# A change to a kernel

A Trainium2 kernel in Tile for eight cores. Each change is traced through the code before it is run; then its result is given, and at the end why.

## The inputs

From the reference program:

~~~python
D_MODEL = 1024
BATCH = 1
SEQ = 256
DEPTH = 2
DEC_BATCH = 1
DEC_SEQ = 1024
PAST_LEN = 512
GRID_W = 64
D_MIX = 2 * D_MODEL
A_INNER = D_MIX // 2
A_HEAD_DIM = 64
A_HEADS = A_INNER // A_HEAD_DIM
A_GROUPS = 4
A_HPG = A_HEADS // A_GROUPS
A_D_STATE = 128
A_GN = A_GROUPS * A_D_STATE
A_CONV = 4
A_CONV_CH = A_INNER + 2 * A_GN
A_CHUNK = 128
A_IN = A_INNER + A_CONV_CH + 2 * A_HEADS
B_CH = D_MIX // 2
B_CONV = 31
B_IN = 3 * B_CH
L0_IN = A_IN + B_IN
L0_OUT = A_INNER + B_CH
C_WIDTH = D_MIX
C_GROUPS = 16
C_GROUP_DIM = C_WIDTH // C_GROUPS
C_CHUNK = 128
L1_IN = 3 * C_WIDTH
ALPHA = (2 * DEPTH) ** 0.25
BETA = (8 * DEPTH) ** -0.25
LN_EPS = 1e-5
RMS_EPS = 1e-5
POS_BASE = 10000.0
kernel_name = "hybrid_ssd_conformer_gmlp_diffusion_step"
_first_inputs = setup_float32
_narrow_inputs = setup_float32
~~~

The reference program's inputs, by name, type and shape, before any split over the cores:

~~~text
x_prompt: bfloat16 [1, 256, 1024]
x_sample: bfloat16 [1, 1024, 1024]
state_ssd_fwd_l0: bfloat16 [1, 16, 64, 128]
state_ssd_bwd_l0: bfloat16 [1, 16, 64, 128]
c: bfloat16 [1, 1024]
c_ctx: bfloat16 [1024]
ada_w_l0: bfloat16 [1024, 3072]
ada_b_l0: bfloat16 [3072]
w_in_l0: bfloat16 [1024, 6176]
a_conv_w_l0: bfloat16 [4, 2048]
a_conv_b_l0: bfloat16 [2048]
a_dt_bias_f_l0: bfloat16 [16]
a_dt_bias_b_l0: bfloat16 [16]
a_log_f_l0: bfloat16 [16]
a_log_b_l0: bfloat16 [16]
a_d_l0: bfloat16 [16]
a_norm_w_l0: bfloat16 [1024]
b_conv_w_l0: bfloat16 [31, 1024]
b_conv_b_l0: bfloat16 [1024]
b_ln_g_l0: bfloat16 [1024]
b_ln_b_l0: bfloat16 [1024]
w_out_l0: bfloat16 [2048, 1024]
ln_g_l0: bfloat16 [1024]
ln_b_l0: bfloat16 [1024]
ada_w_l1: bfloat16 [1024, 3072]
ada_b_l1: bfloat16 [3072]
w_in_l1: bfloat16 [1024, 6144]
c_ln_g_l1: bfloat16 [2048]
c_ln_b_l1: bfloat16 [2048]
c_ws_l1: bfloat16 [16, 128, 128]
c_bs_l1: bfloat16 [16, 128]
w_out_l1: bfloat16 [2048, 1024]
ln_g_l1: bfloat16 [1024]
ln_b_l1: bfloat16 [1024]
~~~

## The kernel

This version passes the check below. Parts that the changes do not touch are left out, as marked.

~~~python
import numpy as np
# ... lines 2 to 7 stand in the diff
OP = mybir.AluOpType
RG = [list(range(8))]
ALPHA = 4.0 ** 0.25
EPS = 1e-5
CORES = ("core_a", "core_b", "hbm")
def input_shard_spec():
    return {
        "ada_w_l0": (None, CORES),
        "ada_w_l1": (None, CORES),
        "ada_b_l0": (CORES,),
        "ada_b_l1": (CORES,),
        "state_ssd_fwd_l0": (None, CORES, None, None),
        "state_ssd_bwd_l0": (None, CORES, None, None),
# ... lines 21 to 28 left out
def _bf(a):
    import jax.numpy as jnp
    return np.asarray(jnp.asarray(a, dtype=jnp.float32).astype(jnp.bfloat16))
def _consts():
# ... lines 33 to 35 left out
    le = (i[:, None] <= i[None, :])
    ge = (i[:, None] >= i[None, :])
    eye = (i[:, None] == i[None, :])
    masks = np.concatenate([gt, lt, le, ge, eye], axis=1).astype(np.float32)
# ... lines 40 to 50 left out
def kernel(tc, ins, outs):
    nc = tc.nc
    ins = {k: v[:] for k, v in ins.items()}
    outs = [o[:] for o in outs]
    pid = nc.partition_id()
# ... lines 56 to 58 left out
    def after(inst, *prev, sync=True):
        cls = mybir.DependencyClass.Sync if sync else mybir.DependencyClass.NoSync
        for p in prev:
            if p is not None:
                tc.add_manual_dep(inst.ins, p.ins.name, mybir.DependencyInfo(cls, mybir.DependencyReason.DATA), reason="order")
    def W(name, cols, w):
        return ins[name].rearrange("(k p) n -> p k n", p=128)[:, :, cols:cols + w]
    from contextlib import ExitStack
    es = ExitStack()
    with es:
        cp = es.enter_context(tc.sbuf_pool(name="const", bufs=1))
        pp = es.enter_context(tc.psum_pool(name="ps", bufs=1))
        sp = es.enter_context(tc.sbuf_pool(name="small", bufs=2))
        t1 = es.enter_context(tc.sbuf_pool(name="tok", bufs=1))
        wop = es.enter_context(tc.sbuf_pool(name="wo", bufs=1, side="right"))
        def ps(tag="mm", shape=(128, 512), dt=F32, bufs=3):
            return pp.tile(list(shape), dt, name=tag, tag=tag, bufs=bufs)
# ... lines 76 to 82 left out
        adab = [cp.tile([1, 384], BF, name=f"adab{l}") for l in range(2)]
        crow = cp.tile([16, 128], BF, name="crow")
        masks = cp.tile([128, 5, 128], BF, name="masks")
        M_GT, M_LT, M_LE, M_GE, EYE = (masks[:, m, :] for m in range(5))
        pos = ap.tile([80, 2048], BF, name="pos")
        w0 = xp.tile([128, 8, 900], BF, name="w0")
        wsrc = ins["w_in_l0"].rearrange("(k p) n -> p k n", p=128)
        bcol = pid // 2
        offs = [3104 + pid * 128, 4128 + pid * 128, 5152 + pid * 128, 1024 + pid * 128,
                2048 + bcol * 128, 2560 + bcol * 128, pid * 128]
        def load_w0(m, eng):
            eng.dma_start(out=w0[:, :, 128 * m:128 * m + 128], in_=wsrc[:, :, bass.ds(offs[m], 128)])
        xpr = ins["x_prompt"].rearrange("o (c p) n -> p (o c) n", p=128)
        xsa = ins["x_sample"].rearrange("o (c p) n -> p (o c) n", p=128)
        xtg = [ap.tile([128, n, 1024], BF, name=f"xtok{i}") for i, n in enumerate((2, 4, 4))]
        q_ = nc.sync
        q_.dma_start(out=adaw[0][:], in_=ins["ada_w_l0"].rearrange("(k p) n -> p k n", p=128))
        nc.scalar.dma_start(out=crow[0:8, :], in_=ins["c_ctx"].rearrange("(k p) -> k p", p=128))
        nc.scalar.dma_start(out=crow[8:16, :], in_=ins["c"].rearrange("o (k p) -> (o k) p", p=128))
        nc.scalar.dma_start(out=masks[:], in_=masks_d[:, :].rearrange("p (m f) -> p m f", m=5))
        nc.scalar.dma_start(out=adab[0][:], in_=ins["ada_b_l0"].rearrange("(o n) -> o n", o=1))
        q_.dma_start(out=xtg[0][:], in_=xpr)
        load_w0(3, q_)
        ones = cp.tile([128, 128], BF, name="ones")
        nc.vector.memset(ones[:], 1.0)
        vr = cp.tile([128, 128], BF, name="vr")
        nc.vector.memset(vr[:], 0.0)
        wbr = cp.tile([32, 128], BF, name="wbr")
        nc.vector.memset(wbr[:], 0.0)
        hrow = cp.tile([1, 10], BF, name="hrow")
        brow = cp.tile([1, 256], BF, name="brow")
        st_in = l0.tile([128, 2, 128], BF, name="st_in")
        cofs = [pid * 128, 1024 + bcol * 128, 1536 + bcol * 128]
        small = []
        for j, nm in enumerate(("a_dt_bias_f_l0", "a_dt_bias_b_l0", "a_log_f_l0", "a_log_b_l0", "a_d_l0")):
            small.append((hrow[:, 2 * j:2 * j + 2], ins[nm].rearrange("(o n) -> o n", o=1)))
        for j in range(3):
            small.append((vr[32 + 4 * j:36 + 4 * j, :], ins["a_conv_w_l0"][:, bass.ds(cofs[j], 128)]))
            small.append((vr[44 + j:45 + j, :], ins["a_conv_b_l0"][bass.ds(cofs[j], 128)].rearrange("(o n) -> o n", o=1)))
        for j in range(2):
            small.append((brow[:, 128 * j:128 * j + 128], ins["a_conv_b_l0"][bass.ds(cofs[j], 128)].rearrange("(o n) -> o n", o=1)))
        small.append((vr[47:48, :], ins["b_conv_b_l0"].rearrange("(o n) -> o n", o=1)))
        for j, nm in enumerate(("b_ln_g_l0", "b_ln_b_l0", "a_norm_w_l0", "ln_g_l0", "ln_b_l0", "ln_g_l1", "ln_b_l1")):
            small.append((vr[48 + 8 * j:56 + 8 * j, :], ins[nm].rearrange("(k p) -> k p", p=128)))
        small.append((vr[104:120, :], ins["c_ln_g_l1"].rearrange("(k p) -> k p", p=128)))
        for k4 in range(8):
            nj = 4 if k4 < 7 else 3
            small.append((wbr[4 * k4:4 * k4 + 4, 0:32 * nj].rearrange("q (j c) -> q j c", c=32),
                          ins["b_conv_w_l0"][4 * k4:4 * k4 + nj, :].rearrange("j (q c) -> q j c", c=32)))
# ... lines 132 to 160 left out
        o1024 = cp.tile([128, 128], BF, name="o1024")
# ... lines 162 to 164 left out
        zrow = cp.tile([1, 512], BF, name="zrow")
# ... lines 166 to 172 left out
        def adaln(l):
            pa = ps("pcs", (128, 6), bufs=2)
# ... lines 175 to 181 left out
            with tc.collective(replica_groups=RG, stream="s0", shared_outs=[al[:]], sems=1) as cc:
                inc = cc.remote_dma_broadcast_einops(al[:], mine[:], remote_sem=cc.sems[0], repeat="R p f -> S p R f")
                cc.wait_inc(cc.sems[0], inc, acquire=[al[:]])
# ... lines 185 to 191 left out
        def evac(out, in_):
            nev[0] += 1
            if nev[0] % 2:
                return nc.vector.tensor_copy(out, in_)
            return nc.scalar.activation(out, in_, ACT.Copy)
        sh0, sc0, ga0 = ada0
        TB = ((0, 256), (256, 512), (768, 512))
        def xT(gi):
            t0, n = TB[gi]
            if t0 == 0:
# ... lines 202 to 207 left out
                for k in range(8):
                    nc.vector.tensor_scalar(hT[:, k, 0:256], hT[:, k, 0:256], sc0[:, k, 0:1], sh0[:, k, 0:1], OP.mult, OP.add)
                return
            for k in range(8):
                p = ps()
                nc.tensor.matmul(p[:], pos[:, 128 * k:128 * k + 128], pos[:, 1024 + t0 - 256:1024 + t0 + 256], start=True, stop=True, skip_group_check=True)
                for q in range(n // 128):
                    nc.tensor.matmul(p[:, 128 * q:128 * q + 128], xtg[gi][:, q, 128 * k:128 * k + 128], EYE,
                                     start=False, stop=True, skip_group_check=True)
                if k % 2:
                    nc.vector.tensor_scalar(hT[:, k, t0:t0 + n], p[:], sc0[:, k, 1:2], sh0[:, k, 1:2], OP.mult, OP.add)
                else:
                    nc.scalar.activation(hT[:, k, t0:t0 + n], p[:], ACT.Identity, scale=sc0[:, k, 1:2], bias=sh0[:, k, 1:2])
        xT(0)
        pv = ps("pcs", (128, 160), BF, bufs=2)
        nc.tensor.transpose(pv[:, 0:128], vr[:], EYE)
        nc.tensor.transpose(pv[:, 128:160], wbr[:], EYE[0:32, 0:32])
        vc = cp.tile([128, 160], F32, name="vc")
        nc.vector.tensor_copy(vc[:], pv[:])
        ph = ps("pcs", (128, 10), bufs=2)
        nc.tensor.matmul(ph[:], ones[0:1, :], hrow[:], start=True, stop=True)
        hb = cp.tile([128, 10], F32, name="hb")
        nc.vector.tensor_copy(hb[:], ph[:])
        dga = xp.tile([128, 12, 128], BF, name="dga")
        for k in range(12):
            nc.gpsimd.tensor_scalar(dga[:, k, :], EYE, vc[:, 32 + k:33 + k], None, OP.mult)
        dI = l0.tile([128, 2, 128], BF, name="dI")
        for h in range(2):
            nc.gpsimd.tensor_scalar(dI[:, h, :], EYE, hb[:, 8 + h:9 + h], None, OP.mult)
        q32 = cp.tile([128, 32], BF, name="q32")
        with nc.allow_low_precision("0/1"):
            nc.vector.tensor_reduce(q32[:], EYE.rearrange("p (b t) -> p t b", b=4), mybir.AxisListType.X, OP.add)
        dgb = xp.tile([128, 8, 4, 32], BF, name="dgb")
        wbh = cp.tile([128, 32], BF, name="wbh")
        nc.vector.tensor_scalar(wbh[:], vc[:, 128:160], 0.5, None, OP.mult)
        nc.gpsimd.tensor_tensor(dgb[:].rearrange("p k q c -> p (k q) c"), wbh[:].unsqueeze(2).broadcast_to([128, 32, 32]),
                                q32[:].unsqueeze(1).broadcast_to([128, 32, 32]), OP.mult)
        x0a = t1.tile([128, 8, 160], BF, name="xa", tag="xa", bufs=1)
        def own_tokens():
            for k0 in (0, 4):
                p = ps(shape=(128, 4, 128))
                for k in range(4):
                    cs = slice(128 * (k0 + k), 128 * (k0 + k) + 128)
                    nc.tensor.matmul(p[:, k, :], xo_s[:, cs], EYE, start=True, stop=False)
                    nc.tensor.matmul(p[:, k, :], pos[:, cs], sel_o[:], start=False, stop=True)
                nc.scalar.activation(x0a[:, k0:k0 + 4, 32:160], p[:], ACT.Copy, scale=ALPHA)
            p = ps(shape=(128, 8, 32))
            for k in range(8):
                nc.tensor.matmul(p[:, k, :], xo_p[:, 128 * k:128 * k + 128], EYE[0:32, 0:32], start=True, stop=True)
            nc.scalar.activation(x0a[:, :, 0:32], p[:], ACT.Copy, scale=ALPHA)
        def proj(m, t0, n):
            p = ps()
# ... lines 260 to 272 left out
        pdt = ps("pcs", (128, 10, 4), bufs=2)
# ... lines 274 to 281 left out
        def in_proj(t0, n):
            for j in range(3):
                p = proj(3 + j, t0, n)
                evac(raw[j][:, RO(t0):RO(t0) + n], p[:, 0:n])
            for c in range(t0 // 128, (t0 + n) // 128):
                for k in range(8):
                    nc.tensor.matmul(pdt[:, c, :], hT[:, k, 128 * c:128 * c + 128], w0[:, k, 896:900], start=(k == 0), stop=False)
                nc.tensor.matmul(pdt[:, c, :], ones[0:1, :], hrow[:, 0:4], start=False, stop=True)
        def conv4(t0, n):
            for j in (1, 2):
                p = ps()
# ... lines 293 to 295 left out
                last_silu.append(nc.scalar.activation(bcT[j - 1][:, t0:t0 + n], p[:, 0:n], ACT.Silu, bias=vc[:, 44 + j:45 + j]))
            for cp2 in range(t0 // 256, (t0 + n) // 256):
                p = ps(shape=(128, 2, 256))
                for q in range(2):
                    c = 2 * cp2 + q
                    o = RO(128 * c)
                    for j in range(2):
                        for k in range(4):
                            nc.tensor.matmul(p[:, q, 128 * j:128 * j + 128], raw[j][:, o + k - 2:o + k + 126], dga[:, 4 * j + k, :], start=(k == 0), stop=False)
                        nc.tensor.matmul(p[:, q, 128 * j:128 * j + 128], ones[0:1, :], brow[:, 128 * j:128 * j + 128], start=False, stop=True)
                last_silu.append(nc.scalar.activation(xsB[:, 2 * cp2:2 * cp2 + 2, :], p[:], ACT.Silu))
# ... lines 307 to 315 left out
        after(spl, *last_silu, sync=False)
        aneg = l0.tile([128, 4], F32, name="aneg")
        ae = nc.scalar.activation(aneg[:], hb[:, 4:8], ACT.Exp)
        after(ae, spl, sync=False)
        dta = l0.tile([128, 10, 4], F32, name="dta")
        nc.vector.scalar_tensor_tensor(dta[:], dt[:], -1.0, aneg[:].unsqueeze(1).broadcast_to([128, 10, 4]), OP.mult, OP.mult)
        own_tokens()
        ada1 = adaln(1)
        ada = [ada0, ada1]
        esa.close()
        wo0 = wop.tile([128, 16, 1024], BF, name="wo", tag="wo", bufs=1)
        so0 = ins["w_out_l0"].rearrange("(k p) n -> p k n", p=128)
        so1 = ins["w_out_l1"].rearrange("(k p) n -> p k n", p=128)
        s1 = ins["w_in_l1"].rearrange("(k p) n -> p k n", p=128)
        for q in range(4):
            nc.sync.dma_start(out=wo0[:, 4 * q:4 * q + 4, :], in_=so0[:, 4 * q:4 * q + 4, :])
        for k in range(8):
# ... lines 333 to 338 stand in the diff
        nc.gpsimd.memset(upad[:, 0:16], 0.0)
        nc.gpsimd.memset(upad[:, 272:288], 0.0)
        nc.gpsimd.memset(upad[:, 1312:1332], 0.0)
        gsrc = l0.tile([128, 8, 160], BF, name="gsrc")
        usrc = l0.tile([128, 8, 160], BF, name="usrc")
        uall = l0.tile([128, 8, 160], BF, name="uall")
        gall = l0.tile([128, 8, 160], BF, name="gall")
        sz = l0.tile([128, 1280], BF, name="sz")
        def tanh_of(p, n):
            th = sp.tile([128, 512], BF, name="th")
            after(nc.scalar.activation(th[:, 0:n], p[:, 0:n], ACT.Tanh, scale=0.5), spl, sync=False)
            return th
        def zp(i):
# ... lines 352 to 354 left out
            nc.vector.scalar_tensor_tensor(sz[:, t0:t0 + n], th[:, 0:n], 1.0, p[:, 0:n], OP.add, OP.mult)
        def glu(i):
# ... lines 357 to 359 left out
            nc.vector.scalar_tensor_tensor(upad[:, UO(t0):UO(t0) + n], th[:, 0:n], 1.0, p[:, 0:n], OP.add, OP.mult)
# ... lines 361 to 364 left out
        def conv31(i):
            t0, n = TB[i]
            p = ps()
# ... lines 368 to 371 left out
            nc.scalar.activation(a2a_view(usrc, t0, n), tokv(p[:, 0:n], t0, n), ACT.Identity, bias=vc[:, 47:48])
        def gatep(i):
# ... lines 374 to 376 left out
            nc.vector.scalar_tensor_tensor(a2a_view(gsrc, t0, n), tokv(th[:, 0:n], t0, n), 1.0, tokv(p[:, 0:n], t0, n), OP.add, OP.mult)
        def a2a_u():
            with tc.collective(replica_groups=RG, stream="u", shared_outs=[uall[:], gall[:]], sems=2) as cc:
                for k, (d, s) in enumerate(((uall, usrc), (gall, gsrc))):
                    inc = cc.remote_dma_broadcast_einops(d[:], s[:], remote_sem=cc.sems[k], rearrange="R p S f -> S p R f")
                    cc.wait_inc(cc.sems[k], inc, acquire=[d[:]])
# ... lines 383 to 385 left out
        pst = ps("pcs", (128, 2, 128), BF, bufs=2)
        for d in range(2):
            nc.tensor.transpose(pst[:, d, :], st_in[:, d, :], EYE)
        H, Hb = [None, None], [None, None]
        seen = set()
        def unit(d, c):
            e_col = 127 if d == 0 else 0
            cs = slice(128 * c, 128 * c + 128)
            first, last = {0: (0, 1), 1: (1, 0)}[d], {0: (1, 9), 1: (0, 2)}[d]
            if c == (0, 1)[d]:
                H[d] = Hb[d] = None
            if c == (2, 9)[d]:
                H[d] = S_.tile([128, 128], F32, name="H", tag=f"H{d}")
                nc.vector.tensor_copy(H[d][:], pst[:, d, :])
                Hb[d] = S_.tile([128, 128], BF, name="Hb", tag=f"Hb{d}")
                nc.vector.tensor_copy(Hb[d][:], pst[:, d, :])
            rh = S_.tile([128, 2, 128], BF, name="rh", tag="rh")
            nc.gpsimd.tensor_tensor(rh[:], masks[:, 2 + d, :].unsqueeze(1).broadcast_to([128, 2, 128]),
                                    dta[:, c, 2 * d:2 * d + 2].unsqueeze(2).broadcast_to([128, 2, 128]), OP.mult)
            p = ps("le", (128, 2, 2, 128), bufs=2)
            nc.tensor.matmul(p[:, 0], M_GT if d == 0 else M_LT, rh[:], start=True, stop=True)
            nc.tensor.matmul(p[:, 1], ones[:], rh[:], start=True, stop=True)
            LE = S_.tile([128, 2, 2, 128], BF, name="LE", tag="LE")
            nc.scalar.activation(LE[:], p[:], ACT.Exp)
            pcs = ps("pcs", (128, 2, 128), bufs=2)
            nc.tensor.matmul(pcs[:, 0, :], BT[:, cs], CT[:, cs], start=True, stop=True)
            cbm = S_.tile([128, 128], BF, name="cbm", tag="cbm")
            nc.vector.tensor_tensor(cbm[:], pcs[:, 0, :], masks[:, 2 + d, :], OP.mult)
            M = S_.tile([128, 2, 128], BF, name="M", tag="M")
            nc.vector.tensor_tensor(M[:], LE[:, 0], cbm[:].unsqueeze(1).broadcast_to([128, 2, 128]), OP.mult)
            ce = S_.tile([128, 2, 128], BF, name="ce", tag="ce")
            nc.vector.tensor_tensor(ce[:], LE[:, 1], CT[:, cs].unsqueeze(1).broadcast_to([128, 2, 128]), OP.mult)
            xs_c = xsB[:, c, 0:128].rearrange("p (h f) -> p h f", h=2)
            xd = S_.tile([128, 2, 64], BF, name="xd", tag="xd")
            nc.gpsimd.tensor_tensor(xd[:], xs_c, dt[:, c, 2 * d:2 * d + 2].unsqueeze(2).broadcast_to([128, 2, 64]), OP.mult)
            need_state = not (c == last[1])
            if need_state:
                xdd = S_.tile([128, 2, 64], BF, name="xdd", tag="xdd")
                nc.vector.tensor_tensor(xdd[:], xd[:], LE[:, 0, :, e_col].unsqueeze(2).broadcast_to([128, 2, 64]), OP.mult)
                nc.tensor.matmul(pcs[:, 1, :], xsB[:, c, 128:256], xdd[:].rearrange("p h f -> p (h f)"), start=True, stop=True)
            py = ps("py", (128, 128), bufs=1)
            second = c in seen
            seen.add(c)
            if second:
                nc.tensor.matmul(py[:], EYE, ypart[:, c, :], start=True, stop=True, skip_group_check=True)
            for h in range(2):
                o = py[64 * h:64 * h + 64, :]
                mm = [(xd[:, h, :], M[:, h, :])]
                if d == 0:
                    mm.append((xsB[:, c, 64 * h:64 * h + 64], dI[:, h, :]))
                if Hb[d] is not None:
                    mm.append((Hb[d][:, 64 * h:64 * h + 64], ce[:, h, :]))
                for n_, (a, b) in enumerate(mm):
                    nc.tensor.matmul(o, a, b, start=(n_ == 0 and not second), stop=(n_ == len(mm) - 1), skip_group_check=second)
            if second:
                nc.vector.tensor_tensor(a2a_view(ysrc, 128 * c, 128), tokv(py[:], 128 * c, 128), tokv(sz[:, cs], 128 * c, 128), OP.mult)
            else:
                nc.scalar.activation(ypart[:, c, :], py[:], ACT.Copy)
            if need_state:
                Hn = S_.tile([128, 128], F32, name="H", tag=f"H{d}")
                if H[d] is None:
                    nc.vector.tensor_copy(Hn[:], pcs[:, 1, :])
                else:
                    for h in range(2):
                        hs = slice(64 * h, 64 * h + 64)
                        nc.vector.scalar_tensor_tensor(Hn[:, hs], H[d][:, hs], LE[:, 1, h, e_col:e_col + 1], pcs[:, 1, hs], OP.mult, OP.add)
                if c == last[0]:
                    nc.gpsimd.tensor_copy(hfin[:, d, :], Hn[:])
                else:
                    Hb[d] = S_.tile([128, 128], BF, name="Hb", tag=f"Hb{d}")
                    nc.vector.tensor_copy(Hb[d][:], Hn[:])
                H[d] = Hn
        zp(0)
        for (d, c) in ((0, 0), (1, 1)):
            unit(d, c)
        glu(0)
        glu(1)
        for (d, c) in ((0, 1), (1, 0)):
            unit(d, c)
        glu(2)
        shifts()
        pf = ps("pcs", (128, 2, 128), BF, bufs=2)
        for d in range(2):
# ... lines 469 to 475 stand in the diff
            for fn, i in filler[2 * s_:2 * s_ + 2]:
# ... lines 477 to 482 stand in the diff
            inc = cc.remote_dma_broadcast_einops(yall[:], ysrc[:], remote_sem=cc.sems[0], rearrange="R p S f -> S p R f")
# ... lines 484 to 510 stand in the diff
            nc.vector.tensor_scalar(y[:].bitcast(I32), v.bitcast(I32), -0.5, float(0x5f3759df), OP.mult, OP.add)
            for it in range(3):
                nc.vector.tensor_tensor(a[:], v, y[:], OP.mult)
                nc.vector.scalar_tensor_tensor(a[:], a[:], -0.5, y[:], OP.mult, OP.mult)
                if it < 2:
                    y2 = pool.tile(shp, F32, name="nwy", tag="nwy", bufs=2)
                    nc.vector.scalar_tensor_tensor(y2[:], a[:], 1.5, y[:], OP.add, OP.mult)
# ... lines 518 to 546 stand in the diff
        nc.vector.tensor_scalar(hq[:], vc[:, 48:64], 0.25, None, OP.mult)
        uth = t0p.tile([128, 8, 160], BF, name="uth")
        for b in range(8):
            nc.scalar.activation(uth[:, b, :], ub[:, b, :], ACT.Tanh, scale=hg[:, b:b + 1], bias=hg[:, 8 + b:9 + b])
            nc.vector.tensor_scalar(ub[:, b, :], ub[:, b, :], hq[:, b:b + 1], hq[:, 8 + b:9 + b], OP.mult, OP.add)
# ... lines 552 to 558 stand in the diff
            p = ps("le", (128, 2, 160), bufs=2)
            for q in range(2):
# ... lines 561 to 598 stand in the diff
        sh1, sc1, ga1 = ada[1]
        lng, lnb = vc[:, 72:80], vc[:, 80:88]
        mg = t1.tile([128, 8, 2], F32, name="mg")
        mb = t1.tile([128, 8, 2], F32, name="mb")
        nc.gpsimd.tensor_tensor(mg[:], sc1[:], lng.unsqueeze(2).broadcast_to([128, 8, 2]), OP.mult)
        nc.gpsimd.tensor_tensor(mb[:], sc1[:], lnb.unsqueeze(2).broadcast_to([128, 8, 2]), OP.mult)
# ... lines 605 to 642 stand in the diff
                nc.tensor.matmul(pvp[32 * b:32 * b + 32, :], h1[:, k, 0:32], w1[1][:, k, 512 * b:512 * b + 512], start=(k == 0), stop=(k == 7),
                                 tile_position=(0, 32 * b))
        bst = l1.tile([128, 6], F32, name="bst")
        nc.vector.bn_stats(bst[:], pvp[:])
        mvp = l1.tile([128, 2], F32, name="mvp")
        nc.vector.bn_aggr(mvp[:], bst[:])
        mm2 = l1.tile([128, 2], F32, name="mm2")
        nc.vector.tensor_copy(mm2[:, 0:1], mvp[:, 0:1])
        nc.vector.scalar_tensor_tensor(mm2[:, 1:2], mvp[:, 0:1], mvp[:, 0:1], mvp[:, 1:2], OP.mult, OP.add)
        qs = l1.tile([128, 4, 32], F32, name="qs")
        nc.vector.tensor_scalar(qs[:], q32[:].unsqueeze(1).broadcast_to([128, 4, 32]), 0.25, None, OP.mult)
        pq = ps("pcs", (128, 2), bufs=2)
        nc.tensor.matmul(pq[:], qs[:].rearrange("p b t -> p (b t)"), mm2[:], start=True, stop=True)
        mq = l1.tile([128, 2], F32, name="mq")
        nc.vector.tensor_copy(mq[:], pq[:])
        vq = l1.tile([128, 2], F32, name="vq")
        nc.vector.tensor_tensor(vq[:, 0:1], mq[:, 0:1], mq[:, 0:1], OP.mult)
        nc.vector.tensor_tensor(vq[:, 0:1], mq[:, 1:2], vq[:, 0:1], OP.subtract)
        nc.vector.tensor_scalar(vq[:, 0:1], vq[:, 0:1], 0.0, EPS, OP.max, OP.add)
        rsqrt(vq[:, 1:2], vq[:, 0:1], l1, True)
        vhp = l1.tile([128, 512], BF, name="vhp")
        nc.vector.tensor_scalar(vhp[:], pvp[:], mq[:, 0:1], vq[:, 1:2], OP.subtract, OP.mult)
        vdram = nc.dram_tensor("vprompt", [8 * 128 * 512], BF)
        vd = vdram[:]
        vmine = nc.dram_tensor("vmine", [128 * 512], BF)
        nc.sync.dma_start(out=vmine[:].rearrange("(p f) -> p f", p=128), in_=vhp[:])
# ... lines 669 to 684 stand in the diff
            pvs.append(p)
        mvs = l1.tile([128, 2], F32, name="mvs")
        nc.vector.bn_aggr(mvs[:], bs4[:].rearrange("p b s -> p (b s)"))
        rs_ = l1.tile([128, 2], F32, name="rs_")
        nc.vector.tensor_scalar(rs_[:, 1:2], mvs[:, 1:2], EPS, None, OP.add)
        rsqrt(rs_[:, 0:1], rs_[:, 1:2], l1, True)
        nc.vector.scalar_tensor_tensor(rs_[:, 1:2], mvs[:, 0:1], -1.0, rs_[:, 0:1], OP.mult, OP.mult)
        for b in range(4):
            if b % 2:
                nc.vector.tensor_scalar(vh[:, 512 * b:512 * b + 512], pvs[b][:], mvs[:, 0:1], rs_[:, 0:1], OP.subtract, OP.mult)
            else:
                nc.scalar.activation(vh[:, 512 * b:512 * b + 512], pvs[b][:], ACT.Identity, scale=rs_[:, 0:1], bias=rs_[:, 1:2])
        ug = l1.tile([128, 16, 160], BF, name="ug")
        trip = [(0, 3), (3, 3), (6, 3), (9, 3), (12, 3), (15, 1)]
        for (b0, nb) in trip:
            pg = ps("mm", (128, 3, 160))
            for b in range(nb):
                for k in range(8):
                    nc.tensor.matmul(pg[:, b, :], w1[2][:, k, 128 * (b0 + b):128 * (b0 + b) + 128], h1[:, k, :], start=(k == 0), stop=(k == 7))
            sg = sp.tile([128, 3, 160], BF, name="sg")
            nc.scalar.activation(sg[:, 0:nb, :], pg[:, 0:nb, :], ACT.Silu)
            pu = ps("mm", (128, 3, 160))
            for b in range(nb):
                for k in range(8):
                    nc.tensor.matmul(pu[:, b, :], w1[0][:, k, 128 * (b0 + b):128 * (b0 + b) + 128], h1[:, k, :], start=(k == 0), stop=(k == 7))
            nc.vector.tensor_tensor(ug[:, b0:b0 + nb, :], pu[:, 0:nb, :], sg[:, 0:nb, :], OP.mult)
        ss = l1.tile([128, 16, 160], BF, name="ss")
        for (b0, nb) in trip:
            p = ps("le", (128, 3, 160), bufs=2)
            for b in range(nb):
                gi = b0 + b
                nc.tensor.matmul(p[:, b, 32:160], vh[:, 128 * gi:128 * gi + 128], wT[:, gi, :], start=True, stop=True)
# ... lines 717 to 740 stand in the diff
~~~

## The check

Each version is built for the chip and then run in the instruction-level simulator with its race detector on. The run must end, and the outputs must be finite and agree with the reference within bounds. A version can fail by a data race, a semaphore race, a deadlock, NaN or inf, wrong values, a read of memory that it has not written, or a refusal by the build. The simulator fills memory that was never written with NaN and refuses most reads of bytes that still belong to an earlier tile. Tile gives a tile its slot at its first write; tiles of one tag take their slots in the order in which the code first writes them, while other ready work may be reordered; a deadlock over slots is found when the kernel is built.

## Change 1, to the kernel above

~~~diff
--- before.py
+++ after.py
@@ -2,6 +2,8 @@
 from concourse import mybir
 import concourse.bass as bass
 import concourse.tile as tile
+from concourse.libnrt import PhysicalAddress, logical_to_physical_core_id
+from concourse.replica_groups import get_dma_mask_from_physical
 BF = mybir.dt.bfloat16
 F32 = mybir.dt.float32
 ACT = mybir.ActivationFunctionType
@@ -333,6 +335,31 @@
             nc.vector.tensor_scalar(wo0[:, k, :], wo0[:, k, :], vc[:, 64 + k:65 + k], None, OP.mult)
         esS = ExitStack()
         S_ = esS.enter_context(tc.sbuf_pool(name="ssd", bufs=3, reuse_waits="tile"))
+        ws = S_.tile([128, 16, 128], BF, name="ws", bufs=1)
+        nc.sync.dma_start(out=ws[:], in_=ins["c_ws_l1"].rearrange("g i j -> i g j"))
+        bB = S_.tile([128, 2048], BF, name="bB", bufs=1)
+        nc.sync.dma_start(out=bB[:], in_=ins["c_ln_b_l1"].rearrange("(o n) -> o n", o=1).broadcast_to([128, 2048]))
+        bs = S_.tile([16, 128], BF, name="bs", bufs=1)
+        nc.sync.dma_start(out=bs[:], in_=ins["c_bs_l1"])
+        wT = cp.tile([128, 16, 128], BF, name="wT")
+        sb_ = cp.tile([128, 16, 160], BF, name="sbias")
+        wTp = cp.tile([128, 16, 32], BF, name="wTp")
+        poff = (pid % 4) * 32
+        def spatial_weights():
+            for q in range(2):
+                p = ps("le", (128, 8, 128), BF, bufs=2)
+                for b in range(8):
+                    nc.tensor.transpose(p[:, b, :], ws[:, 8 * q + b, :], EYE)
+                evac(wT[:, 8 * q:8 * q + 8, :], p[:])
+            nc.gpsimd.tensor_copy(wTp[:], wT[:, :, bass.ds(poff, 32)])
+            for q in range(4):
+                p = ps("pcs", (128, 4, 128), bufs=2)
+                for b in range(4):
+                    gi = 4 * q + b
+                    nc.tensor.matmul(p[:, b, :], bB[:, 128 * gi:128 * gi + 128], wT[:, gi, :], start=True, stop=False)
+                    nc.tensor.matmul(p[:, b, :], EYE[0:16, gi:gi + 1].broadcast_to([16, 128]), bs[:], start=False, stop=True)
+                evac(sb_[:, 4 * q:4 * q + 4, 32:160], p[:])
+            nc.gpsimd.tensor_copy(sb_[:, :, 0:32], sb_[:, :, bass.ds(poff + 32, 32)])
         upad = xp.tile([128, 1332], BF, name="upad")
         U4 = xp.tile([128, 4, 1328], BF, name="U4")
         UO = lambda t0: 16 + t0 if t0 < 256 else 288 + t0 - 256
@@ -469,7 +496,7 @@
             nc.tensor.transpose(pf[:, d, :], hfin[:, d, :], EYE)
         hmine = l0.tile([128, 2, 128], BF, name="hmine")
         nc.scalar.activation(hmine[:], pf[:], ACT.Copy)
-        filler = [(zp, 1), (zp, 2), (gatep, 0), (gatep, 1), (gatep, 2), (conv31, 0), (conv31, 1), (conv31, 2)]
+        filler = [(gatep, 0), (gatep, 1), (gatep, 2), (zp, 1), (zp, 2), (conv31, 0), (conv31, 1), (conv31, 2)]
         for s_ in range(8):
             unit(0, 2 + s_)
             unit(1, 9 - s_)
@@ -477,6 +504,7 @@
                 fn(i)
             if s_ == 3:
                 a2a_u()
+        spatial_weights()
         yall = l0.tile([128, 8, 160], BF, name="yall")
         hall = l0.tile([128, 8, 256], BF, name="hall")
         with tc.collective(replica_groups=RG, stream="s2", shared_outs=[yall[:], hall[:]], sems=2) as cc:
@@ -484,27 +512,22 @@
             cc.wait_inc(cc.sems[0], inc, acquire=[yall[:]])
             inc = cc.remote_dma_broadcast_einops(hall[:], hmine[:].rearrange("p d n -> p (d n)"), remote_sem=cc.sems[1], repeat="R p f -> S p R f")
             cc.wait_inc(cc.sems[1], inc, acquire=[hall[:]])
-        for d in range(2):
-            nc.sync.dma_start(out=outs[2 + d].rearrange("o h p n -> (o h p) n").rearrange("(r q) n -> q r n", q=128),
-                              in_=hall[:, :, 128 * d:128 * d + 128])
         esS.close()
         esx.close()
         t0p = es0.enter_context(tc.sbuf_pool(name="t0", bufs=1, reuse_waits="tile"))
         w1p = es.enter_context(tc.sbuf_pool(name="w1v", bufs=1, side="right", reuse_waits="tile"))
         w1 = [None] * 3
-        def load_w1(b, pool):
+        def load_w1(b, pool, behind=None):
             w1[b] = pool.tile([128, 8, 2048], BF, name=f"w1_{b}", tag=f"w1_{b}", bufs=1)
             for k in range(0, 8, 2):
-                nc.sync.dma_start(out=w1[b][:, k:k + 2, :], in_=s1[:, k:k + 2, 2048 * b:2048 * b + 2048])
+                after(nc.sync.dma_start(out=w1[b][:, k:k + 2, :], in_=s1[:, k:k + 2, 2048 * b:2048 * b + 2048]), behind)
         load_w1(1, w1p)
-        def rsqrt(out, v, pool, newton):
+        def rsqrt(out, v, pool, newton=False):
             shp = list(v.shape)
             if not newton:
                 t = pool.tile(shp, F32, name="rq", tag="rq", bufs=1)
-                i = nc.scalar.activation(t[:], v, ACT.Sqrt)
-                with nc.allow_low_precision("bf16 factor"):
-                    nc.vector.reciprocal(out, t[:])
-                return i
+                nc.scalar.activation(t[:], v, ACT.Ln)
+                return nc.scalar.activation(out, t[:], ACT.Exp, scale=-0.5)
             y = pool.tile(shp, F32, name="nwy", tag="nwy", bufs=2)
             a = pool.tile(shp, F32, name="nwa", tag="nwa", bufs=1)
             I32 = mybir.dt.int32
@@ -518,29 +541,29 @@
                     y = y2
                 else:
                     nc.vector.scalar_tensor_tensor(out, a[:], 1.5, y[:], OP.add, OP.mult)
-        def stats(src, sq, pool, newton=False):
-            p = ps("le", (128, 2, 160), bufs=2)
-            for b in range(8):
-                nc.tensor.matmul(p[:, 0, :], o1024[:], src[:, b, :], start=(b == 0), stop=(b == 7))
-            for b in range(8):
-                nc.tensor.matmul(p[:, 1, :], o1024[:], sq[:, b, :], start=(b == 0), stop=(b == 7))
-            mean = pool.tile([128, 160], F32, name="mean", tag="mean", bufs=1)
-            nc.vector.tensor_copy(mean[:], p[:, 0, :])
-            m2 = pool.tile([128, 160], F32, name="m2", tag="m2", bufs=1)
-            nc.vector.tensor_tensor(m2[:], mean[:], mean[:], OP.mult)
+        def rstd_mr(p, n, pool, newton=False):
+            m2 = pool.tile([128, n], F32, name="m2", tag="m2", bufs=1)
+            nc.scalar.activation(m2[:], p[:, 0, :], ACT.Square)
             nc.vector.tensor_tensor(m2[:], p[:, 1, :], m2[:], OP.subtract)
-            rstd = pool.tile([128, 160], BF, name="rstd", tag="rstd", bufs=1)
+            rstd = pool.tile([128, n], BF, name="rstd", tag="rstd", bufs=1)
             nc.vector.tensor_scalar(m2[:], m2[:], 0.0, EPS, OP.max, OP.add)
             rsqrt(rstd[:], m2[:], pool, newton)
-            return mean, rstd
-        def bc8(t):
-            return t[:].unsqueeze(1).broadcast_to([128, 8, 160])
+            mr = pool.tile([128, n], BF, name="mr", tag="mr", bufs=1)
+            nc.vector.tensor_tensor(mr[:], p[:, 0, :], rstd[:], OP.mult)
+            return rstd, mr
+        def bc(t, nb):
+            return t[:].unsqueeze(1).broadcast_to([128, nb, t.shape[-1]])
         usq = t0p.tile([128, 8, 160], BF, name="sq", tag="sq")
         nc.gpsimd.tensor_tensor(usq[:], uall[:], uall[:], OP.mult)
-        mean, rstd = stats(uall, usq, t0p, newton=True)
+        pst = ps("le", (128, 2, 160), bufs=2)
+        for b in range(8):
+            nc.tensor.matmul(pst[:, 0, :], o1024[:], uall[:, b, :], start=(b == 0), stop=(b == 7))
+        for b in range(8):
+            nc.tensor.matmul(pst[:, 1, :], o1024[:], usq[:, b, :], start=(b == 0), stop=(b == 7))
+        rstd, mr = rstd_mr(pst, 160, t0p, newton=True)
         ub = t0p.tile([128, 8, 160], BF, name="ub")
-        nc.vector.tensor_tensor(ub[:], uall[:], bc8(mean), OP.subtract)
-        nc.vector.tensor_tensor(ub[:], ub[:], bc8(rstd), OP.mult)
+        nc.vector.tensor_tensor(ub[:], uall[:], bc(rstd, 8), OP.mult)
+        nc.vector.tensor_tensor(ub[:], ub[:], bc(mr, 8), OP.subtract)
         hg = t0p.tile([128, 16], F32, name="hg")
         nc.vector.tensor_scalar(hg[:], vc[:, 48:64], 0.5, None, OP.mult)
         hq = t0p.tile([128, 16], F32, name="hq")
@@ -552,7 +575,8 @@
         nc.vector.tensor_tensor(ub[:], ub[:], gall[:], OP.mult)
         nc.vector.scalar_tensor_tensor(ub[:], uth[:], 1.0, ub[:], OP.add, OP.mult)
         ysq = t0p.tile([128, 8, 160], BF, name="sq", tag="sq")
-        nc.vector.tensor_tensor(ysq[:], yall[:], yall[:], OP.mult)
+        yfirst = nc.vector.tensor_tensor(ysq[:, 0:4, :], yall[:, 0:4, :], yall[:, 0:4, :], OP.mult)
+        nc.scalar.activation(ysq[:, 4:8, :], yall[:, 4:8, :], ACT.Square)
         yr = t0p.tile([128, 4, 160], BF, name="yr")
         yv = t0p.tile([128, 4, 160], F32, name="yv")
         for gg in range(2):
@@ -561,38 +585,50 @@
                 for b in range(2):
                     nc.tensor.matmul(p[:, q, :], o256[:], ysq[:, 4 * gg + 2 * q + b, :], start=(b == 0), stop=(b == 1))
             nc.vector.tensor_scalar(yv[:, 2 * gg:2 * gg + 2, :], p[:], 4 * EPS, None, OP.add)
-        rsqrt(yr[:], yv[:], t0p, False)
+        rsqrt(yr[:], yv[:], t0p)
         yn = t0p.tile([128, 8, 160], BF, name="yn")
         nc.vector.tensor_tensor(yn[:].rearrange("p (g b) t -> p g b t", g=4), yall[:].rearrange("p (g b) t -> p g b t", g=4),
                                 yr[:].unsqueeze(2).broadcast_to([128, 4, 2, 160]), OP.mult)
-        def out_ln(wo, kin, x_res, gate, pool):
-            groups = ((0, 3), (3, 3), (6, 2))
+        def out_ln(wo, kin, x_res, gate, pool, c0, n, groups, tags, newton=False):
             accs = []
             for gi, (b0, nb) in enumerate(groups):
-                p = pp.tile([128, 3, 160], F32, name="acc", tag="mm", bufs=3)
-                nc.tensor.matmul(p[:, 0:nb, :], zrow[:, 0:128], zrow[:, 0:160 * nb], start=True, stop=True, skip_group_check=True)
+                p = pp.tile([128, nb, n], F32, name="acc", tag=tags[gi][0], bufs=tags[gi][1])
+                nc.tensor.matmul(p[:], zrow[:, 0:128], zrow[:, 0:n * nb], start=True, stop=True, skip_group_check=True)
                 accs.append((p, b0, nb))
-            for ki, (kt, kk, wk) in enumerate(kin):
-                for (p, b0, nb) in accs:
+            r = pool.tile([128, 8, n], BF, name="r", tag="r", bufs=2)
+            sq = pool.tile([128, 8, n], BF, name="sq", tag="sq", bufs=1)
+            pst = ps("le", (128, 2, n), bufs=2)
+            nc.tensor.matmul(pst[:], zrow[:, 0:128], zrow[:, 0:2 * n], start=True, stop=True, skip_group_check=True)
+            h = len(kin) // 2
+            for (p, b0, nb), ks in [(a, kin[0:h]) for a in accs] + [(a, kin[h:]) for a in accs]:
+                last = ks[-1] is kin[-1]
+                for i, (kt, kk, wk) in enumerate(ks):
                     for b in range(nb):
-                        nc.tensor.matmul(p[:, b, :], wo[:, wk, 128 * (b0 + b):128 * (b0 + b) + 128], kt[:, kk, :],
-                                         start=False, stop=(ki == len(kin) - 1), skip_group_check=True)
-            r = pool.tile([128, 8, 160], BF, name="r", tag="r", bufs=1)
-            for (p, b0, nb) in accs:
+                        nc.tensor.matmul(p[:, b, :], wo[:, wk, 128 * (b0 + b):128 * (b0 + b) + 128], kt[:, kk, c0:c0 + n],
+                                         start=False, stop=(last and i == len(ks) - 1), skip_group_check=True)
+                if not last:
+                    continue
                 for b in range(nb):
                     for (a, z, cnd) in ((0, 32, 0), (32, 160, 1)):
-                        nc.vector.scalar_tensor_tensor(r[:, b0 + b, a:z], p[:, b, a:z], gate[:, b0 + b, cnd:cnd + 1], x_res[:, b0 + b, a:z], OP.mult, OP.add)
-            sq = pool.tile([128, 8, 160], BF, name="sq", tag="sq", bufs=1)
-            nc.vector.tensor_tensor(sq[:], r[:], r[:], OP.mult)
-            mean, rstd = stats(r, sq, pool)
-            nc.vector.tensor_tensor(r[:], r[:], bc8(mean), OP.subtract)
-            nc.vector.tensor_tensor(r[:], r[:], bc8(rstd), OP.mult)
-            return r
-        xh = out_ln(wo0, [(ub, k, 8 + k) for k in range(8)] + [(yn, k, k) for k in range(8)], x0a, ga0, t1)
+                        a, z = max(a, c0), min(z, c0 + n)
+                        if a < z:
+                            nc.vector.scalar_tensor_tensor(r[:, b0 + b, a - c0:z - c0], p[:, b, a - c0:z - c0], gate[:, b0 + b, cnd:cnd + 1],
+                                                           x_res[:, b0 + b, a:z], OP.mult, OP.add)
+                nc.scalar.activation(sq[:, b0:b0 + nb, :], r[:, b0:b0 + nb, :], ACT.Square)
+                for b in range(b0, b0 + nb):
+                    nc.tensor.matmul(pst[:, 0, :], o1024[:], r[:, b, :], start=False, stop=(b == 7), skip_group_check=True)
+                for b in range(b0, b0 + nb):
+                    nc.tensor.matmul(pst[:, 1, :], o1024[:], sq[:, b, :], start=False, stop=(b == 7), skip_group_check=True)
+            return (r, *rstd_mr(pst, n, pool, newton))
+        G3 = ((0, 3), (3, 3), (6, 2))
+        xh, rstd, mr = out_ln(wo0, [(ub, k, 8 + k) for k in range(8)] + [(yn, k, k) for k in range(8)], x0a, ga0, t1, 0, 160, G3, [("mm", 3)] * 3)
         es0.close()
         w1q = es.enter_context(tc.sbuf_pool(name="w1q", bufs=1, side="right", reuse_waits="tile"))
-        load_w1(2, w1q)
-        load_w1(0, w1q)
+        load_w1(2, w1q, yfirst)
+        load_w1(0, w1q, yfirst)
+        for d in range(2):
+            nc.scalar.dma_start(out=outs[2 + d].rearrange("o h p n -> (o h p) n").rearrange("(r q) n -> q r n", q=128),
+                                in_=hall[:, :, 128 * d:128 * d + 128])
         wo1 = wop.tile([128, 16, 1024], BF, name="wo", tag="wo", bufs=1)
         for q in range(4):
             nc.sync.dma_start(out=wo1[:, 4 * q:4 * q + 4, :], in_=so1[:, 4 * q:4 * q + 4, :])
@@ -605,38 +641,18 @@
         nc.gpsimd.tensor_tensor(mb[:], mb[:], sh1, OP.add)
         h1 = t1.tile([128, 8, 160], BF, name="h1")
         x1a = t1.tile([128, 8, 160], BF, name="xa", tag="xa", bufs=1)
-        for k in range(8):
-            for (a, z, cnd) in ((0, 32, 0), (32, 160, 1)):
-                nc.vector.tensor_scalar(h1[:, k, a:z], xh[:, k, a:z], mg[:, k, cnd:cnd + 1], mb[:, k, cnd:cnd + 1], OP.mult, OP.add)
+        for k0 in range(0, 8, 2):
+            ks = slice(k0, k0 + 2)
+            nc.vector.tensor_tensor(xh[:, ks, :], xh[:, ks, :], bc(rstd, 2), OP.mult)
+            nc.vector.tensor_tensor(xh[:, ks, :], xh[:, ks, :], bc(mr, 2), OP.subtract)
+            for k in (k0, k0 + 1):
+                for (a, z, cnd) in ((0, 32, 0), (32, 160, 1)):
+                    nc.vector.tensor_scalar(h1[:, k, a:z], xh[:, k, a:z], mg[:, k, cnd:cnd + 1], mb[:, k, cnd:cnd + 1], OP.mult, OP.add)
         lnga = t1.tile([128, 16], F32, name="lnga")
         nc.gpsimd.tensor_scalar(lnga[:], vc[:, 72:88], ALPHA, None, OP.mult)
         for k in range(8):
             nc.gpsimd.tensor_scalar(x1a[:, k, :], xh[:, k, :], lnga[:, k:k + 1], lnga[:, 8 + k:9 + k], OP.mult, OP.add)
         l1 = es.enter_context(tc.sbuf_pool(name="l1", bufs=1, reuse_waits="tile"))
-        ws = l1.tile([128, 16, 128], BF, name="ws", tag="a")
-        nc.scalar.dma_start(out=ws[:], in_=ins["c_ws_l1"].rearrange("g i j -> i g j"))
-        bB = l1.tile([128, 2048], BF, name="bB", tag="b")
-        nc.scalar.dma_start(out=bB[:], in_=ins["c_ln_b_l1"].rearrange("(o n) -> o n", o=1).broadcast_to([128, 2048]))
-        bs = l1.tile([1, 2048], BF, name="bs")
-        nc.scalar.dma_start(out=bs[:], in_=ins["c_bs_l1"].rearrange("g i -> (g i)").rearrange("(o n) -> o n", o=1))
-        wT = l1.tile([128, 16, 128], BF, name="wT")
-        for q in range(2):
-            p = ps("le", (128, 8, 128), BF, bufs=2)
-            for b in range(8):
-                nc.tensor.transpose(p[:, b, :], ws[:, 8 * q + b, :], EYE)
-            evac(wT[:, 8 * q:8 * q + 8, :], p[:])
-        sb_ = l1.tile([128, 16, 160], BF, name="sbias")
-        wTp = l1.tile([128, 16, 32], BF, name="wTp")
-        poff = (pid % 4) * 32
-        nc.gpsimd.tensor_copy(wTp[:], wT[:, :, bass.ds(poff, 32)])
-        for q in range(4):
-            p = ps("pcs", (128, 4, 128), bufs=2)
-            for b in range(4):
-                gi = 4 * q + b
-                nc.tensor.matmul(p[:, b, :], bB[:, 128 * gi:128 * gi + 128], wT[:, gi, :], start=True, stop=False)
-                nc.tensor.matmul(p[:, b, :], ones[0:1, :], bs[:, 128 * gi:128 * gi + 128], start=False, stop=True)
-            evac(sb_[:, 4 * q:4 * q + 4, 32:160], p[:])
-        nc.gpsimd.tensor_copy(sb_[:, :, 0:32], sb_[:, :, bass.ds(poff + 32, 32)])
         pvp = ps("py", (128, 512), bufs=1)
         for k in range(8):
             for b in range(4):
@@ -669,16 +685,16 @@
         with tc.collective(replica_groups=RG, stream="s3", shared_outs=[vd], sems=1) as cc:
             inc = cc.remote_dma_broadcast_einops(vd, vmine[:], remote_sem=cc.sems[0], repeat="R c -> S (R c)")
             cc.wait_inc(cc.sems[0], inc, acquire=[vd])
-        vp = l1.tile([128, 4, 512], BF, name="vp", tag="b")
+        vp = l1.tile([128, 4, 512], BF, name="vp")
         vview = vd.rearrange("(c r b t f) -> c r t b f", c=2, r=4, b=4, t=32)
         cidx = pid // 4
         for q in range(4):
             nc.sync.dma_start(out=vp[32 * q:32 * q + 32, :, :], in_=vview[bass.ds(cidx, 1), q].squeeze(0) if False else vview[bass.ds(cidx, 1), q].rearrange("c t b f -> (c t) b f"))
-        vh = l1.tile([128, 2048], BF, name="vh", tag="a")
+        vh = l1.tile([128, 2048], BF, name="vh")
         pvs = []
         bs4 = l1.tile([128, 4, 6], F32, name="bs4")
         for b in range(4):
-            p = ps() if b < 3 else ps("pcs", bufs=2)
+            p = ps("le" if b < 2 else "pcs", bufs=2)
             for k in range(8):
                 nc.tensor.matmul(p[:], h1[:, k, 32:160], w1[1][:, k, 512 * b:512 * b + 512], start=(k == 0), stop=(k == 7))
             nc.vector.bn_stats(bs4[:, b, :], p[:])
@@ -717,24 +733,40 @@
                 nc.tensor.matmul(p[:, b, 0:32], vp[:, gi // 4, 128 * (gi % 4):128 * (gi % 4) + 128], wTp[:, gi, :], start=True, stop=True)
                 nc.vector.scalar_tensor_tensor(ss[:, gi, :], p[:, b, :], vc[:, 104 + gi:105 + gi], sb_[:, gi, :], OP.mult, OP.add)
             nc.vector.tensor_tensor(ug[:, b0:b0 + nb, :], ug[:, b0:b0 + nb, :], ss[:, b0:b0 + nb, :], OP.mult)
-        xf = out_ln(wo1, [(ug, k, k) for k in range(16)], x1a, ga1, t1)
-        xo = l1.tile([128, 8, 160], BF, name="xo")
-        for k in range(8):
-            nc.vector.tensor_scalar(xo[:, k, :], xf[:, k, :], vc[:, 88 + k:89 + k], vc[:, 96 + k:97 + k], OP.mult, OP.add)
-        pts = ps("le", (128, 8, 128), BF, bufs=2)
-        ptp = ps("le", (128, 8, 128), BF, bufs=2)
-        for k in range(8):
-            nc.tensor.transpose(pts[:, k, :], xo[:, k, 32:160], EYE)
-            nc.tensor.transpose(ptp[0:32, k, :], xo[:, k, 0:32], EYE)
-        fs = l1.tile([128, 1024], BF, name="fs")
-        fp = l1.tile([32, 1024], BF, name="fp")
-        nc.vector.tensor_copy(fs[:], pts[:].rearrange("p k f -> p (k f)"))
-        nc.scalar.activation(fp[:], ptp[0:32].rearrange("p k f -> p (k f)"), ACT.Copy)
-        fsa = w1p.tile([128, 8, 1024], BF, name="fsa", tag="w1_1", bufs=1)
+        fsa = w1p.tile([64, 8, 1024], BF, name="fsa", tag="w1_1", bufs=1)
         fpa = w1q.tile([32, 8, 1024], BF, name="fpa", tag="w1_2", bufs=1)
-        with tc.collective(replica_groups=RG, stream="s0", shared_outs=[fsa[:], fpa[:]], sems=2) as cc:
-            for k, (d, s) in enumerate(((fpa, fp), (fsa, fs))):
-                inc = cc.remote_dma_broadcast_einops(d[:], s[:], remote_sem=cc.sems[k], repeat="R p f -> S p R f")
-                cc.wait_inc(cc.sems[k], inc, acquire=[d[:]])
-        nc.sync.dma_start(out=outs[0].rearrange("o (r p) f -> p (o r) f", r=8), in_=fpa[:])
-        nc.scalar.dma_start(out=outs[1].rearrange("o (r p) f -> p (o r) f", r=8), in_=fsa[:])
+        def finish(c0, n, dsts, tags, stream):
+            xf, rstd, mr = out_ln(wo1, [(ug, k, k) for k in range(16)], x1a, ga1, t1, c0, n, ((0, 4), (4, 4)), tags)
+            nc.vector.tensor_tensor(xf[:], xf[:], bc(rstd, 8), OP.mult)
+            nc.vector.tensor_tensor(xf[:], xf[:], bc(mr, 8), OP.subtract)
+            for k in range(8):
+                nc.vector.tensor_scalar(xf[:, k, :], xf[:, k, :], vc[:, 88 + k:89 + k], vc[:, 96 + k:97 + k], OP.mult, OP.add)
+            srcs = []
+            for i, (d, a, z, w) in enumerate(dsts):
+                pt = ps("py" if i else "le", (128, 8, 128), BF, bufs=1 if i else 2)
+                for k in range(8):
+                    nc.tensor.transpose(pt[0:z - a, k, :], xf[:, k, a - c0:z - c0], EYE)
+                f = l1.tile([z - a, 1024], BF, name=f"f{a}")
+                if i:
+                    nc.scalar.activation(f[:], pt[0:z - a].rearrange("p k f -> p (k f)"), ACT.Copy)
+                else:
+                    nc.vector.tensor_copy(f[:], pt[0:z - a].rearrange("p k f -> p (k f)"))
+                srcs.append(f)
+            with tc.collective(replica_groups=RG, stream=stream, shared_outs=[d[:] for (d, *_) in dsts], sems=len(dsts)) as cc:
+                for arm in tc.SwitchCoreId([mybir.EngineType.Pool], n=128):
+                    rank = arm.logical % 8
+                    phys = [logical_to_physical_core_id(arm.logical - rank + r_, arm.node_id_4, trn_type="TRN2") for r_ in range(8)]
+                    tgt = PhysicalAddress.from_phys(phys[0], node_id=arm.node_id_4)
+                    masks_ = [get_dma_mask_from_physical(p_, phys[0]) for p_ in phys]
+                    mask = masks_[rank]
+                    for k, ((d, a, z, w), f) in enumerate(zip(dsts, srcs)):
+                        cc.remote_dma(d[:, rank, :], f[:], remote_sem=cc.sems[k], pid=tgt.pnc, routing_id=tgt.rid, dma_engine_mask=mask)
+                    if rank == 0:
+                        for k, (d, a, z, w) in enumerate(dsts):
+                            cc.wait_inc(cc.sems[k], sum(bin(m_).count("1") for m_ in masks_), acquire=[d[:]])
+            for k, (d, a, z, w) in enumerate(dsts):
+                nc.sync.dma_start(out=w, in_=d[:])
+        o1 = outs[1].rearrange("o (r p) f -> p (o r) f", r=8)
+        fsb = w1q.tile([64, 8, 1024], BF, name="fsb", tag="w1_0", bufs=1)
+        finish(0, 96, [(fpa, 0, 32, outs[0].rearrange("o (r p) f -> p (o r) f", r=8)), (fsa, 32, 96, o1[0:64])], [("mm", 3)] * 2, "f0")
+        finish(96, 64, [(fsb, 96, 160, o1[64:128])], [("mm", 3), ("pcs", 2)], "f1")
~~~

### Trace

1. The hunks, in order.
 - Imports: `PhysicalAddress`, `logical_to_physical_core_id`, `get_dma_mask_from_physical`.
 - `ws`, `bB`, `bs` move into pool `ssd`, and `wT`, `sb_`, `wTp` into `const`. `spatial_weights()` uses tags "le" and "pcs".
 - The filler order puts `gatep` before `zp`. `spatial_weights()` runs after the units.
 - The `hall` output DMAs move behind `es0.close()`, onto the scalar queue. `load_w1` gains `behind`. `rsqrt` uses Ln and Exp.
 - `stats` becomes `rstd_mr`, applied as x*rstd - mean*rstd. `ysq` is split between VectorE and ScalarE.
 - `out_ln` takes a column window, groups and tags, and accumulates its statistics in one "le" bank.
 - The h1 loop normalises `xh` in pairs. `vp` and `vh` lose their shared tags. `pvs` uses "le" twice and "pcs" twice.
 - The tail is two `finish` calls. Each sends to one core by `cc.remote_dma` and then stores `fpa`, `fsa` or `fsb`.

2. `spatial_weights`. Does the bias matmul still select row gi? The stationary operand `EYE[0:16, gi:gi+1].broadcast_to([16, 128])` is one in row gi for all 128 columns, and `bs` is [16,128]. The product is therefore bs[gi, f] on every partition. At gi=0, 7 and 15 the column lies within 0..15. The K=16 operands both start at partition 0. A BF tile (128,8,128) is 2048 bytes, one bank, and (128,4,128) F32 is also 2048. `ws`, `bB` and `bs` are read before `esS.close()`. Closed by `spatial_weights()` standing above that line.

3. Filler order. Does a consumer run before its producer? At s_=0 `gatep` 0 and 1 run, at s_=1 `gatep` 2 and `zp` 1, at s_=2 `zp` 2 and `conv31` 0, and at s_=3 `conv31` 1 and 2, then `a2a_u()`. The first second visit is at s_=4: `unit(0, 6)`, since d=1 met c=6 at s_=3. `sz` is complete by then.

4. Moved `hall` reads. Is `hall` still alive? It is `l0.tile(...)`, and the new reads follow `es0.close()`. The line binding `l0` to an exit stack is left out, so whether `l0` is closed there cannot be settled. No verdict rests on this.

5. `rstd_mr` operands. `m2 = p[:,1,:] - m2` has one PSUM input, and `mr = p[:,0,:] * rstd` has one. ScalarE's Square reads PSUM, which is legal. The Ln input is at least EPS after `0.0, EPS, OP.max, OP.add`, and `yv` adds 4*EPS, so Ln stays finite. Exp with scale -0.5 gives v^-0.5. Closed.

6. Accumulation in `out_ln`. Does one `start=True` erase another sum? Each acc tile is zeroed by one matmul over the whole used width: 480 columns for nb=3 and n=160, 384 for nb=4 and n=96, 256 for n=64, with `zrow` 512 wide. `pst` is zeroed over 2n = 320, 192 or 128 columns. Every later matmul has `start=False`. The Trainium skill, on the PSUM page, says such a matmul adds where the has_written bit is set, and the zeroing matmul set those bits. For `uall`, the second `start=True` clears bits only after the first sum is complete, and the data stay. Closed.

7. The half split. For 16 entries h=8, and with `G3` the list is acc 0, 1, 2 with kin[0:8], then the same with kin[8:]. `last` is true only for the second three. Windows for c0=0, n=96 are (0,32) and (32,96). For c0=96 the first gives a=96, z=32 and is skipped, and the second gives (96,160). Closed by `if a < z:`.

8. PSUM slots. mm 3 + le 2 + pcs 2 + py 1 = 8 banks. `pvs` holds both "le" and both "pcs" slots until `vh` is written. The next "le" writer is the `ss` loop, after `vh`. `pq`, in "pcs", is read into `mq` before. In `finish` 0, `pst` and `pt` take "le", and the prompt `pt` takes "py". In `finish` 1, one acc takes "mm" and one "pcs". No holder waits for a later tile of its own tag.

9. SBUF slots. `r` has bufs=2: the xh slot, `finish` 0, then `finish` 1 in the xh slot, whose readers (h1 and x1a) are long done. `load_w1(2, w1q, yfirst)` waits for a VectorE product of `yall`, which needs no later sync DMA. No cycle appears.

10. Tail indices. `finish(0, 96)` sends columns 0:32 to `fpa` and 32:96 to `fsa` [64,8,1024], stored to `o1[0:64]`. `finish(96, 64)` sends 96:160 to `fsb`, stored to `o1[64:128]`. Transposed blocks are 32 or 64 partitions by 128. The shapes agree.

11. Who writes `fpa`, `fsa` and `fsb` on each core? The only writer is `cc.remote_dma(d[:, rank, :], f[:], ..., pid=tgt.pnc, routing_id=tgt.rid, ...)`, with `tgt = PhysicalAddress.from_phys(phys[0], ...)`. For rank 0 the target is itself, at d[:,0,:]. For rank 3 it is core 0, at d[:,3,:]. For rank 7 it is core 0, at d[:,7,:]. Core 0 thus gets all eight slices, and cores 1 to 7 get none. The removed code used `remote_dma_broadcast_einops` with `rearrange="R p f -> S p R f"`, which filled every core.

12. Who waits? `if rank == 0:` holds `cc.wait_inc`, so only core 0 waits, for the sum of bits over eight masks. Each of the eight senders raises the same semaphore at core 0. Whether each mask bit is one increment lies inside the builder and is not printed.

13. Who reads? `nc.sync.dma_start(out=w, in_=d[:])` stands outside the `SwitchCoreId` loop and outside any rank test. Every core issues it. On cores 1 to 7 `fpa` is new in tag "w1_2", `fsa` in "w1_1" and `fsb` in "w1_0". The bytes there were last written by `load_w1`, as weights of the earlier tiles. No instruction on those cores, and no arriving DMA, writes the new tiles.

14. Could that read be harmless? If only core 0's output were compared, stale finite weights elsewhere would not alter the comparison. The stated check, however, also refuses a read of bytes still belonging to an earlier tile, and this read happens on seven cores whatever is compared afterwards. Whether `shared_outs` makes the simulator count the bytes as handed over on a non-receiving core is not shown.

15. Weighing. The arithmetic, PSUM and slot steps close. The placement of `hall` stays open on a left-out line. The certain finding on every schedule is steps 11 to 13: the final store reads `fpa` (and then `fsa` and `fsb`) on cores 1 to 7, where no write under those names exists. The forecast is a refused read of an earlier tile's bytes, first at the store of `fpa` or `fsa` after stream "f0". The residual chance of passing lies in ownership passing with the collective and only core 0's results being compared.

Verdict before the run: it reads memory that it has not written, or goes out of bounds (chance of passing: 40 in 100).

### Result

The version read memory that it had not written, or went out of bounds.

~~~text
concourse.bass_interp.WorkerFailure: Worker process crashed during simulation: 2 (exit code 1), 3 (exit code 1), 4 (exit code 1), 5 (exit code 1), 6 (exit code 1), 7 (exit code 1), 8 (exit code 1)
Worker 2 raised RuntimeError: Attempt to read data for sbuf tensor fpa_2700 (id: 321) accessed memory that's potentially conflicting with
- w1_2_2148 (line 521, id: 284)
(The other workers' errors are in this exception's `raised`, and on stderr.)
~~~

## Trying a fix

Steps 11 to 13 found this fault. `fpa_2700` (id 321) is `fpa` in tag "w1_2", still holding `w1_2_2148` (id 284, line 521). Workers 2 to 8 match ranks 1 to 7, which receive no slice. Every core stores, so every core must receive, in both `finish` calls.

~~~diff
--- before.py
+++ after.py
@@ -754,15 +754,7 @@
                 srcs.append(f)
             with tc.collective(replica_groups=RG, stream=stream, shared_outs=[d[:] for (d, *_) in dsts], sems=len(dsts)) as cc:
-                for arm in tc.SwitchCoreId([mybir.EngineType.Pool], n=128):
-                    rank = arm.logical % 8
-                    phys = [logical_to_physical_core_id(arm.logical - rank + r_, arm.node_id_4, trn_type="TRN2") for r_ in range(8)]
-                    tgt = PhysicalAddress.from_phys(phys[0], node_id=arm.node_id_4)
-                    masks_ = [get_dma_mask_from_physical(p_, phys[0]) for p_ in phys]
-                    mask = masks_[rank]
-                    for k, ((d, a, z, w), f) in enumerate(zip(dsts, srcs)):
-                        cc.remote_dma(d[:, rank, :], f[:], remote_sem=cc.sems[k], pid=tgt.pnc, routing_id=tgt.rid, dma_engine_mask=mask)
-                    if rank == 0:
-                        for k, (d, a, z, w) in enumerate(dsts):
-                            cc.wait_inc(cc.sems[k], sum(bin(m_).count("1") for m_ in masks_), acquire=[d[:]])
+                for k, ((d, a, z, w), f) in enumerate(zip(dsts, srcs)):
+                    inc = cc.remote_dma_broadcast_einops(d[:], f[:], remote_sem=cc.sems[k], repeat="R p f -> S p R f")
+                    cc.wait_inc(cc.sems[k], inc, acquire=[d[:]])
             for k, (d, a, z, w) in enumerate(dsts):
                 nc.sync.dma_start(out=w, in_=d[:])
~~~

Each sender now fills its slice of `fpa`, `fsa` and `fsb` on all eight cores, and `wait_inc` orders every store after the count of 16. The two windows and streams of the change stay. The call form is that of the removed tail. No tile is added, so SBUF and PSUM totals hold. Remaining risks are a fault that the crash hid, such as the lifetime of `hall`, a race around the reused weight slots, or numeric error. Chance of passing: 80 in 100.

The patched version passed the check.

The run confirms that the broadcast cures the refused reads and that the crash hid no further fault that the check finds in the code that the patch leaves unchanged; the patched version was not run on a chip. It gives up the gather to one core and leaves the three imported names unused in the tail. The try's "so every core must receive" goes too far: limiting the stores to rank 0 is another conceivable repair, which no run tested. No other printed collective sends to one core only.

## Why change 1 failed

The rule that decides is the check's own: it refuses most reads of bytes that still belong to an earlier tile, the read of these stores among them, whatever another core received. Before the change, the removed broadcast wrote every core's gather tiles, and the `acquire=` of its `wait_inc` held that core's stores back. On a chip the failing version would store leftover weights to `outs` on seven cores; core 0's result would not suffer from this fault. That matters only if those outputs are used, which the printed code does not show.

The trace in hindsight. The forecast was right. Steps 11 and 13 decided it. The message settles step 14's doubt: `shared_outs` did not hand the bytes over on a non-receiving core. Step 12, "Who waits? `if rank == 0:` holds `cc.wait_inc`, so only core 0 waits", is false as to the wait: `cc.wait_inc`, as called here, only declares a count and executes nothing. What waits for it is the later store, after the join, and the join pads the other arms up to the largest count. The finding does not rest on this. Three details elsewhere are false, without effect on the verdict. Step 3's "The first second visit is at s_=4" holds only within the loop: `unit(0, 1)` and `unit(1, 0)` are second visits before it, and `zp(0)` has already written the part of `sz` that they read. Step 8 has the tags of `pt` the wrong way round: the prompt columns come first in `dsts`, so their `pt` takes "le", and columns 32 to 96 take "py". Step 11 quotes the removed broadcast with `rearrange=`, but it reads `repeat="R p f -> S p R f"`; it did fill every core. Step 4 rested on a left-out line and said so; the patched version leaves that code unchanged and passed.

To carry over. When a broadcast to all cores is replaced by a gather to one, check that every read of the destination left outside the rank test has a write of that tile on the cores that receive nothing, above all where the tile reuses an earlier tile's slot.
